# A change to a kernel

A Trainium2 kernel in raw Bass. Each change is traced through the code before it is run; then its result is given, and at the end why.

## The inputs

From the reference program:

~~~python
D_MODEL = 1024
BATCH = 1
SEQ = 512
DEPTH = 2
DEC_BATCH = 1
DEC_SEQ = 32
PAST_LEN = 128
CHUNK = 64
N_EVEN = (DEPTH + 1) // 2
N_ODD = DEPTH // 2
ALPHA = (2 * DEPTH) ** 0.25
BETA = (8 * DEPTH) ** -0.25
LN_EPS = 1e-5
D_MIX = D_MODEL
GLA_HEADS = 4
GLA_DV = D_MIX // 2 // GLA_HEADS
GLA_DK = GLA_DV // 2
GLA_GATE_RANK = 16
GLA_GATE_TAU = 16.0
POOL_GROUPS = 4
POOL_WIDTH = D_MIX // 2
POOL_CH = POOL_WIDTH // POOL_GROUPS
POOL_WINDOWS = (2, 4, 8, 16)
POOL_HIST = 15
D_IN_EVEN = 2 * GLA_HEADS * GLA_DK + 2 * GLA_HEADS * GLA_DV + GLA_GATE_RANK + POOL_WIDTH
MLA_HEADS = 8
MLA_NOPE = 64
MLA_ROPE = 32
MLA_V = 64
MLA_Q_RANK = 256
MLA_KV_RANK = 128
ROPE_THETA = 10000.0
ATTN_Q_BLOCK = 128
MLA_SCALE = (MLA_NOPE + MLA_ROPE) ** -0.5
GMLP_GROUPS = 4
GMLP_WIDTH = D_MIX - MLA_HEADS * MLA_V
GMLP_CH = GMLP_WIDTH // GMLP_GROUPS
GMLP_CHUNK = 128
D_IN_ODD = MLA_Q_RANK + MLA_KV_RANK + MLA_ROPE + 2 * GMLP_WIDTH
N_GROUPS = 4
EXPERTS_PER_GROUP = 8
TOP_K = 2
~~~

The reference program's inputs, by name, type and shape:

~~~text
x_prompt: float32 [1, 512, 1024]
x_sample: float32 [1, 32, 1024]
state_gla: float32 [1, 1, 4, 64, 128]
state_pool: float32 [1, 1, 15, 512]
cache_mla_ckv: float32 [1, 1, 128, 128]
cache_mla_kpe: float32 [1, 1, 128, 32]
w_in_even: float32 [1, 1024, 2064]
w_gate_up: float32 [1, 16, 256]
b_gate: float32 [1, 256]
gla_norm_g: float32 [1, 128]
pool_w: float32 [1, 4, 128, 128]
pool_scale: float32 [1, 512]
w_out_even: float32 [1, 1024, 1024]
w_in_odd: float32 [1, 1024, 1440]
mla_q_norm_g: float32 [1, 256]
mla_w_uq: float32 [1, 256, 768]
mla_kv_norm_g: float32 [1, 128]
mla_w_uk: float32 [1, 128, 512]
mla_w_uv: float32 [1, 128, 512]
gmlp_norm_g: float32 [1, 512]
gmlp_norm_b: float32 [1, 512]
gmlp_ws: float32 [1, 4, 128, 128]
gmlp_bs: float32 [1, 4, 128]
w_out_odd: float32 [1, 1024, 1024]
ln_mix_g: float32 [2, 1024]
ln_mix_b: float32 [2, 1024]
router_group_w: float32 [2, 1024, 4]
router_group_b: float32 [2, 4]
router_expert_w: float32 [2, 1024, 32]
router_expert_b: float32 [2, 32]
expert_w1: float32 [2, 32, 1024, 256]
expert_w3: float32 [2, 32, 1024, 256]
expert_w2: float32 [2, 32, 256, 1024]
ln_ffn_g: float32 [2, 1024]
ln_ffn_b: float32 [2, 1024]
~~~

## The kernel

This version passes the check below. Parts that the changes do not touch are left out, as marked.

~~~python
import concourse.bass as bass
from concourse import mybir
from contextlib import ExitStack
import numpy as np
F32 = mybir.dt.float32
I32 = mybir.dt.int32
U32 = mybir.dt.uint32
ALU = mybir.AluOpType
ACT = mybir.ActivationFunctionType
AX = mybir.AxisListType
P = 128
DM = 1024
KT = DM // P
SEQ, DEC, PAST = 512, 32, 128
TOK = SEQ + DEC
ROWS = [128, 128, 128, 128, 32]
NT = len(ROWS)
DEPTH = 2
ALPHA = float((2 * DEPTH) ** 0.25)
EPS = 1e-5
NE, DE = 32, 256
NG, EPG = 4, 8
SLOTS = 64
OVER = 2 * TOK // SLOTS + 1
MAXB = NE + OVER
EXTRA = [2, 5, 8, 11]
PEELED = 12
BIG = 1e30
HALF = DM // 2
MH, MN, MR, MV = 8, 64, 32, 64
QW, QR = MN + MR, 256
AW, MW = QR + P + MR, 512
SCALE = float((MN + MR) ** -0.5)
GH, GK, GV, GR = 4, 64, 128, 16
# ... lines 35 to 38 left out
def constant_table():
# ... lines 40 to 45 left out
    put(c, "iota", np.tile(np.arange(P)[None, :], (P, 1)))
    put(c, "iota_slot", np.tile((np.arange(P) % SLOTS)[None, :], (P, 1)))
# ... lines 48 to 51 left out
    put(c, "fills", np.tile(np.arange(9)[None, :] * SLOTS, (P, 1)))
    put(c, "pairs", np.tile(np.arange(OVER // 2)[None, :] * 2.0, (P, 1)))
# ... lines 54 to 61 left out
        before = (i[:, None] - P) > (i[None, :] - w)
# ... lines 63 to 84 left out
class Constants:
    def __init__(self, nc, ctx, S, group, name):
        first, width = S.places["group " + group]
        self.places, self.tile = S.places, ctx.enter_context(nc.sbuf_tensor(name, [P, width], F32))
# ... lines 89 to 92 left out
class Stage(ExitStack):
# ... lines 94 to 96 left out
    def sb(self, name, shape, dt=F32):
        return self.enter_context(self.nc.sbuf_tensor(self.prefix + name, shape, dt))
    def sem(self, name):
        self.sems.append(self.nc.alloc_semaphore(self.prefix + "s_" + name))
        return self.sems[-1]
# ... lines 102 to 109 left out
        self.sem, self.n = sem, 0
# ... lines 111 to 158 left out
class Weights(Stage):
    W13, W2 = KT * 2 * DE, 2 * DM
    def __init__(self, nc, S, layer):
        super().__init__(nc, f"w{layer}_")
        self.S, self.layer, self.more = S, layer, None
        self.in13 = [self.sem(f"in13_{j}") for j in range(2 + len(EXTRA))]
        self.in2 = [self.sem(f"in2_{j}") for j in range(2 + len(EXTRA))]
# ... lines 166 to 180 left out
    def load13(self, sp, e, j):
        for i, name in enumerate(("expert_w1", "expert_w3")):
            sp.dma_start(self.w13(j)[:, i, :, :, :], self.S.d[name][self.layer, bass.ds(e, 1), :, :].rearrange("e (h p k) n -> p (e h) k n", h=2, k=4)).then_inc(self.in13[j], 16)
    def load2(self, sp, e, j):
        sp.dma_start(self.w2(j), self.S.d["expert_w2"][self.layer, bass.ds(e, 1), :, :].rearrange("e (p f) n -> p (e f) n", f=2)).then_inc(self.in2[j], 16)
    def load_first(self, sp, places):
        for m in range(PEELED):
            if self.turn[m] == 1 and self.place[m] in places:
                self.load13(sp, m, self.place[m])
                self.load2(sp, m, self.place[m])
def out_products(T, lower, upper, t, catT, wo):
    n = ROWS[t]
    if t < 4:
        for h, bank in enumerate((lower, upper)):
            for k in range(KT):
                mm = T.matmul(bank[0:n, :], catT[:, k, 0:n], wo[:, k, h * HALF:(h + 1) * HALF], start=(k == 0), stop=(k == KT - 1))
    else:
        for k in range(KT):
            for q in range(4):
                mm = T.matmul(lower[DEC * q:DEC * (q + 1), 0:256], catT[:, k, 0:n], wo[:, k, q * 256:(q + 1) * 256], start=(k == 0), stop=(k == KT - 1))
    return mm
def residual(V, lower, upper, t, x_tok, s):
    n = ROWS[t]
    parts = [(lower[0:n, :], HALF), (upper[0:n, :], HALF)] if t < 4 else [(lower[DEC * q:DEC * (q + 1), 0:256], 256) for q in range(4)]
    for i, (y, width) in enumerate(parts):
        cols = slice(i * width, (i + 1) * width)
        ins = V.scalar_tensor_tensor(s[0:n, cols], x_tok[0:n, t, cols], ALPHA, y, ALU.mult, ALU.add)
    return ins
def even_mixer(nc, S, W):
    bank, x_tok, ident = S.bank, S.x_tok, S.ident("ident")
    QK = 2 * GH * GK
    VW = GH * GV
    COLS = [0, QK, QK + VW, QK + 2 * VW + GR]
    GCOL = QK + 2 * VW
    CH = [(0, 64), (64, 128)]
    with Stage(nc, "m0_") as ctx:
        sb, sem = ctx.sb, ctx.sem
        C = Constants(nc, ctx, S, "even", "m0_const")
        w = [S.shared[:, c * KT * 512:(c + 1) * KT * 512].rearrange("p (k n) -> p k n", k=KT) for c in range(4)]
        wg = sb("wg", [P, KT, GR])
        wo = sb("wo", [P, KT, DM])
        xT = sb("xT", [P, KT, TOK])
        gT = sb("gT", [32, TOK])
        wgu = sb("wgu", [GR + 1, GH * GK])
        pw = sb("pw", [P, 4, P])
        pscale = sb("pscale", [P, 4])
        gn = sb("gn", [P, GV])
        hist = sb("hist", [15, 512])
        state = sb("state", [P, 2, 2, GV])
        state_s = sb("state_s", [P, 2, 2, GV])
        qk = sb("qk", [P, 2, QK])
        v = sb("v", [P, 2, VW])
        r = sb("r", [P, 2, VW])
        xp = sb("xp", [P, 3, 512])
        za = sb("za", [P, 256])
        zb = sb("zb", [P, 256])
        la = zb
        bT = sb("bT", [P, 2, P])
        dm_ = sb("dmid", [P, 2, P])
        de = sb("dend", [P, 2, P])
        e1 = sb("e1", [P, 4, 2, P])
        q1 = sb("q1", [P, 2, 2, P])
        k1, k2 = e1[:, 1, :, :], e1[:, 2, :, :]
        q2 = sb("q2", [P, 2, P])
        k2t = sb("k2t", [P, 256])
        sT = sb("sT", [P, GH, P])
        ssq = sb("ssq", [P, GH])
        rs = sb("rs", [P, GH])
        sq = S.shared[:, 4 * KT * 512:4 * KT * 512 + GV]
        co = sb("co", [P, VW])
        er = co
        mixT = sb("mixT", [P, 4, P])
        catT = sb("catT", [P, KT, P])
        s = sb("s", [P, DM])
        ln = Norm(nc, sb, sem, "mix")
        x_in, c_in, g_in, small = sem("x_in"), sem("c_in"), sem("g_in"), sem("small")
        w_in = [sem(f"w_in{c}") for c in range(4)]
        wo_in, st_out = sem("wo_in"), sem("st_out")
        p_xT, a_xT, p_g, a_g = sem("p_xT"), sem("a_xT"), sem("p_g"), sem("a_g")
        p_in, in_sb = sem("p_in"), sem("in_sb")
        p_z, d_la, p_b, d_q, p_s, d_s = sem("p_z"), sem("d_la"), sem("p_b"), sem("d_q"), sem("p_s"), sem("d_s")
        p_k2, a_k2, p_mix, a_mix, p_pool, a_pool = sem("p_k2"), sem("a_k2"), sem("p_mix"), sem("a_mix"), sem("p_pool"), sem("a_pool")
        p_sps, p_oc, d_st, d_o, p_c, a_c = sem("p_sps"), sem("p_oc"), sem("d_st"), sem("d_o"), sem("p_c"), sem("a_c")
        p_y, d_y, a_gate, d_gate, a_exp, d_d, a_sq, d_sq, a_rs = (sem(x) for x in ("p_y", "d_y", "a_gate", "d_gate", "a_exp", "d_d", "a_sq", "d_sq", "a_rs"))
        a_er, d_r, g_r, d_zero = sem("a_er"), sem("d_r"), sem("g_r"), sem("d_zero")
        dch, ach = Chain(sem("d_chain")), Chain(sem("a_chain"))
        NCH = [2, 2, 2, 2, 1]
        CDONE = [0, 2, 4, 6, 8, 9]
        block = ctx.enter_context(nc.Block(no_gpsimd_drain=True))
        D = S.d
        @block.sync
        def _(sp):
            sp.dma_start(x_tok[:, 0:2, :], D["x_prompt"][0, 0:256, :].rearrange("(t p) d -> p t d", p=P)).then_inc(x_in, 16)
            sp.dma_start(S.ident.tile[:], S.ident.source).then_inc(c_in, 16)
            sp.dma_start(x_tok[:, 2:4, :], D["x_prompt"][0, 256:512, :].rearrange("(t p) d -> p t d", p=P)).then_inc(x_in, 16)
            sp.dma_start(x_tok[0:DEC, 4, :], D["x_sample"][0]).then_inc(x_in, 16)
            win = D["w_in_even"][0].rearrange("(k p) n -> p k n", p=P)
            sp.dma_start(wg[:], win[:, :, GCOL:GCOL + GR]).then_inc(g_in, 16)
            for c in range(4):
                sp.dma_start(w[c], win[:, :, COLS[c]:COLS[c] + 512]).then_inc(w_in[c], 16)
            sp.dma_start(wo[:], D["w_out_even"][0].rearrange("(k p) n -> p k n", p=P)).then_inc(wo_in, 16)
            sp.wait_ge(p_in, 4 * NT)
            W.load_first(sp, range(2))
            for t, dst in ((3, S.o["gla_state_prompt"]), (4, S.o["gla_state_sample"])):
                sp.wait_ge(d_st, CDONE[t + 1])
                src = state if t == 3 else state_s
                for h in range(2):
                    sp.dma_start(dst[0, 0].rearrange("(m h) k v -> h k m v", h=2)[h], src[64 * h:64 * h + 64, :, h, :]).then_inc(S.out_done, 16)
            for t in range(NT):
                sp.wait_ge(ln.done, t + 1)
                n = ROWS[t]
                sp.dma_start(S.x_rows.rearrange("(t h) c -> t (h c)", h=2)[t * P:t * P + n, :], x_tok[0:n, t, :]).then_inc(st_out, 16)
            sp.wait_ge(st_out, 16 * NT)
        @block.scalar
        def _(act):
            A = nc.scalar
            def alink(ins):
                act.wait_ge(ach.sem, ach.inc(ins))
            act.dma_start(C.tile[:], C.source).then_inc(small, 16)
            act.dma_start(wgu[0:GR, :], D["w_gate_up"][0]).then_inc(small, 16)
            act.dma_start(wgu[GR:GR + 1, :], D["b_gate"][0:1, :]).then_inc(small, 16)
            act.dma_start(pw[:], D["pool_w"][0].rearrange("g c d -> c g d")).then_inc(small, 16)
            act.dma_start(pscale[:], D["pool_scale"]).then_inc(small, 16)
            act.dma_start(gn[:], D["gla_norm_g"][0:1, :].to_broadcast([P, GV])).then_inc(small, 16)
            act.dma_start(hist[:], D["state_pool"][0, 0]).then_inc(small, 16)
            act.wait_ge(d_zero, 3)
            for h in range(2):
                act.dma_start(state_s[64 * h:64 * h + 64, :, h, :], D["state_gla"][0, 0].rearrange("(m h) k v -> h k m v", h=2)[h]).then_inc(small, 16)
            act.dma_start(ln.g[:], D["ln_mix_g"][0:1, :].to_broadcast([P, DM])).then_inc(small, 16)
            act.dma_start(ln.b[:], D["ln_mix_b"][0:1, :].to_broadcast([P, DM])).then_inc(small, 16)
            for i in range(2 * NT):
                t, h = i // 2, i % 2
                n = ROWS[t]
                act.wait_ge(p_xT, i + 1)
                A.activation(xT[:, 4 * h:4 * h + 4, t * P:t * P + n], bank[i % 4][:].rearrange("p (k n) -> p k n", k=4)[:, :, 0:n], ACT.Copy).then_inc(a_xT, 1)
            act.wait_ge(p_g, 1)
            for h in range(2):
                ins = A.activation(gT[0:GR, h * 272:(h + 1) * 272], bank[4 + h][0:GR, 0:272], ACT.Copy)
            ins.then_inc(a_g, 1)
            def evacuate(t, c):
                n = ROWS[t]
                act.wait_ge(p_in, 4 * t + c + 1)
                if t >= 2:
                    if c == 0:
                        act.wait_ge(p_b, t - 1)
                    elif c == 1:
                        act.wait_ge(p_oc, CDONE[t - 1])
                    elif c == 2:
                        act.wait_ge(d_o, t - 1)
# ... lines 330 to 387 left out
        def _(dve):
            V = nc.vector
# ... lines 390 to 397 left out
            for t, n in enumerate(ROWS):
# ... lines 399 to 455 left out
                dve.wait_ge(p_y, t + 1)
                link(residual(V, bank[2], bank[3], t, x_tok, s))
                dve.sem_inc(d_y, 1)
                ln.vector(dve, t, n, s, x_tok[:, t, :])
        @block.gpsimd
        def _(pool):
            G = nc.gpsimd
            pool.wait_ge(small, 176)
            for t, n in enumerate(ROWS):
                pool.wait_ge(d_r, t + 1)
                G.tensor_tensor(r[0:n, t % 2, :].rearrange("p (h v) -> p h v", h=GH), r[0:n, t % 2, :].rearrange("p (h v) -> p h v", h=GH),
                                gn[0:n, :].unsqueeze(1).to_broadcast([n, GH, GV]), ALU.mult).then_inc(g_r, 1)
                if t >= 3:
                    pool.wait_ge(in_sb, 4 * t + 4)
                    dst = S.o["pool_state_prompt"] if t == 3 else S.o["pool_state_sample"]
                    pool.dma_start(dst[0, 0], xp[n - 15:n, t % 3, :]).then_inc(S.out_pool, 16)
                ln.pool(pool, t, n, s, x_tok[:, t, :])
            pool.wait_ge(ln.done, NT)
            pool.wait_ge(S.out_pool, 32)
        @block.tensor
        def _(pe):
            T = nc.tensor
            pe.wait_ge(c_in, 16)
            for t, n in enumerate(ROWS):
                if t == 0:
                    pe.wait_ge(x_in, 48)
                for h in range(2):
# ... lines 483 to 485 left out
                    for q in range(4):
                        k = 4 * h + q
                        mm = T.transpose(bank[i % 4][:, q * P:q * P + n], x_tok[0:n, t, k * P:(k + 1) * P], ident[0:n, 0:n])
                    mm.then_inc(p_xT, 1)
            pe.wait_ge(a_xT, 2 * NT)
# ... lines 491 to 516 left out
            for t, n in enumerate(ROWS):
# ... lines 518 to 591 left out
                pe.wait_ge(a_c, t + 1)
                pe.wait_ge(wo_in, 16)
                if t >= 1:
                    pe.wait_ge(d_y, t)
                mm = out_products(T, bank[2], bank[3], t, catT, wo)
                mm.then_inc(p_y, 1)
def odd_mixer(nc, S, W):
    bank, x_tok, ident, D = S.bank, S.x_tok, S.ident("ident"), S.d
    KEYS = SEQ + PAST + DEC
    FIRST, FW = [0, AW, AW + MW], [AW, MW, MW]
    KPOS = [0, 128, 256, 384, SEQ + PAST]
    with Stage(nc, "m1_") as ctx:
        sb = ctx.sb
        qT = sb("qT", [P, MH, TOK])
        kT = sb("kT", [P, MH, KEYS])
        val = sb("val", [P, NT + 1, MH * MV])
        u = sb("u", [P, NT, MW])
        with Stage(nc, "m1w_") as wc, ExitStack() as inner:
# ... lines 610 to 617 left out
            combine(nc, S, 0, (xT, load_w))
            pc = inner.enter_context(Stage(nc, "m1p_"))
            pb, sem = pc.sb, pc.sem
            C = Constants(nc, pc, S, "rope", "m1_const")
# ... lines 622 to 655 left out
            dch, ach, gch = Chain(sem("d_chain")), Chain(sem("a_chain")), Chain(sem("g_chain"))
            block = pc.enter_context(nc.Block(no_gpsimd_drain=True))
            @block.sync
            def _(sp):
                for t, n in enumerate(ROWS):
                    sp.wait_ge(d_n, t + 1)
                    sp.wait_ge(d_kpe, t + 1)
                    part = (lambda a: a[0, 0, t * P:t * P + n, :]) if t < 4 else (lambda a: a[0, 0])
                    which = "prompt" if t < 4 else "sample"
                    sp.dma_start(part(S.o["mla_ckv_" + which]), ckvn[0:n, t, :]).then_inc(S.out_done, 16)
                    sp.dma_start(part(S.o["mla_kpe_" + which]), kst[0:n, t, MN:QW]).then_inc(S.out_done, 16)
                sp.wait_ge(g_vn, NT)
                sp.dma_start(S.o["gmlp_v_sample"][0, 0], gv[0:DEC, (NT - 1) % 2, :]).then_inc(S.out_done, 16)
                sp.wait_ge(S.out_done, S.OUT_ODD)
            @block.scalar
            def _(act):
                A = nc.scalar
# ... lines 673 to 750 left out
            def _(dve):
                V = nc.vector
# ... lines 753 to 817 left out
            def _(pool):
                G = nc.gpsimd
                G.memset(qT[QW:P, :, :], 0.0).then_inc(g_zero, 1)
                G.memset(kT[QW:P, :, :], 0.0).then_inc(g_zero, 1)
                pool.wait_ge(g_zero, 2)
                pool.wait_ge(small, 128)
                for t, n in enumerate(ROWS):
                    i = t % 2
                    pool.wait_ge(d_vs, t + 1)
                    pool.wait_ge(gch.sem, gch.inc(G.tensor_tensor(gv[0:n, i, :], gv[0:n, i, :], vg[0:n, :], ALU.mult)))
                    G.tensor_tensor(gv[0:n, i, :], gv[0:n, i, :], vb[0:n, :], ALU.add).then_inc(g_vn, 1)
                pool.wait_ge(g_vn, NT)
            @block.tensor
            def _(pe):
                T = nc.tensor
# ... lines 833 to 892 left out
                        pe.wait_ge(a_qT, t)
                    for h in range(MH):
                        mm = T.transpose(bank[6 + h // 4][0:QW, (h % 4) * P:(h % 4) * P + n], qr[0:n, h, :], ident[0:n, 0:n])
                    mm.then_inc(p_qT, 1)
                pe.wait_ge(cache_in, 32)
                pe.wait_ge(d_val, NT)
                small_transposes(NT, PAST, False)
                pe.wait_ge(d_val, NT + 1)
                pe.wait_ge(in_sb, 3 * NT)
                for i in range(8):
                    pair, part = i // 2, i % 2
                    keys = slice(0, SEQ) if part == 0 else slice(SEQ, KEYS)
                    if i >= 4:
                        pe.wait_ge(a_k, i - 3)
                    if i == 3:
                        pe.wait_ge(d_val, NT + 2)
                    if i == 2:
                        pe.wait_ge(d_gated, NT)
                    T.matmul(bank[i % 4][:, 0:keys.stop - keys.start], wuk[:, pair * P:(pair + 1) * P], ckvT[:, keys], start=True, stop=True).then_inc(p_k, 1)
                pe.wait_ge(a_qT, NT)
                for i, (at, rows) in enumerate([(0, P), (128, P), (256, P), (384, P), (SEQ, PAST), (SEQ + PAST, DEC)]):
                    if i >= 4:
                        pe.wait_ge(d_val, NT + 2 + i - 3)
                    T.matmul(bank[4 + i % 4][0:rows, :], ckvT[:, at:at + rows], wuv[:], start=True, stop=True).then_inc(p_val, 1)
        with Stage(nc, "m1a_") as ac:
            ab, sem = ac.sb, ac.sem
            wo = ab("wo", [P, KT, DM])
            pr = ab("pr", [P, 3, SEQ])
            pT = ab("pT", [P, 4, 4, P])
            mx = ab("mx", [P, 3])
            nb = ab("nb", [P, 3])
            den = ab("den", [P, 3])
            diag = ab("diag", [P, 3, P])
            free = S.shared[:, 2 * (W.W13 + W.W2):]
            catT, s = free[:, 0:KT * P].rearrange("p (k n) -> p k n", k=KT), free[:, KT * P:KT * P + DM]
            ln = Norm(nc, ab, sem, "mix")
            wo_in, ln_in, st_out = sem("wo_in"), sem("ln_in"), sem("st_out")
            p_s, d_nb, a_p, d_den, g_diag, p_pT, d_pT, p_o, a_o, p_c, a_c, p_y, d_y = (
                sem(x) for x in ("p_s", "d_nb", "a_p", "d_den", "g_diag", "p_pT", "d_pT", "p_o", "a_o", "p_c", "a_c", "p_y", "d_y"))
            dch = Chain(sem("d_chain"))
            items = [(t, h) for t in range(NT) for h in range(MH)]
            KB = [[(k, k * P, P) for k in range(t + 1)] for t in range(4)] + [[(4, SEQ, PAST), (5, SEQ + PAST, DEC)]]
            WIDTH = [sum(r for _, _, r in b) for b in KB]
            OUT_AT = 2
            LN_AT = OUT_AT + 2
            N_ITEMS = len(items)
            def tile_before(i, head):
                t, h = items[i]
                return t - 1 if t >= 1 and h == head else None
            block = ac.enter_context(nc.Block(no_gpsimd_drain=True))
            @block.sync
            def _(sp):
                sp.dma_start(wo[:], D["w_out_odd"][0].rearrange("(k p) n -> p k n", p=P)).then_inc(wo_in, 16)
                sp.dma_start(ln.g[:], D["ln_mix_g"][1:2, :].to_broadcast([P, DM])).then_inc(ln_in, 16)
                sp.dma_start(ln.b[:], D["ln_mix_b"][1:2, :].to_broadcast([P, DM])).then_inc(ln_in, 16)
                W.load_first(sp, range(2))
                for t, n in enumerate(ROWS):
                    sp.wait_ge(ln.done, t + 1)
                    sp.dma_start(S.x_rows.rearrange("(t h) c -> t (h c)", h=2)[t * P:t * P + n, :], x_tok[0:n, t, :]).then_inc(st_out, 16)
                sp.wait_ge(st_out, 16 * NT)
            @block.tensor
            def _(pe):
                T = nc.tensor
                def scores(i):
                    t, h = items[i]
                    n, first = ROWS[t], KB[t][0][1]
                    if i >= 3:
                        pe.wait_ge(a_p, i - 2)
                    T.matmul(bank[i % 3][0:n, 0:WIDTH[t]], qT[:, h, t * P:t * P + n], kT[:, h, first:first + WIDTH[t]], start=True, stop=True).then_inc(p_s, 1)
                def turn(i):
                    t, h = items[i]
                    n = ROWS[t]
                    pe.wait_ge(g_diag, i + 1)
                    if i >= 2:
                        pe.wait_ge(d_pT, i - 1)
                    for b, (_, at, rows) in enumerate(KB[t]):
                        mm = T.matmul(bank[3 + i % 2][0:rows, b * P:b * P + n], pr[0:n, i % 3, b * P:b * P + rows], diag[0:n, i % 3, 0:n],
                                      start=(b == 0), stop=(b == len(KB[t]) - 1), skip_group_check=True)
                    mm.then_inc(p_pT, 1)
                def weigh(pair):
                    t, h = items[2 * pair]
                    n = ROWS[t]
                    pe.wait_ge(d_pT, 2 * pair + 2)
                    if h == 0 and t >= 1:
                        pe.wait_ge(a_o, t)
                    for b, (slot, _, rows) in enumerate(KB[t]):
                        for e in range(2):
                            mm = T.matmul(bank[5][MV * e:MV * (e + 1), h // 2 * P:h // 2 * P + n], val[0:rows, slot, (h + e) * MV:(h + e + 1) * MV],
                                          pT[0:rows, (2 * pair + e) % 4, b, 0:n], start=(h == 0 and b == 0), stop=(h == MH - 2 and b == len(KB[t]) - 1),
                                          skip_group_check=True)
                    mm.then_inc(p_o, 1)
                def output(t):
                    n = ROWS[t]
                    if t >= 1:
                        pe.wait_ge(d_y, t)
                    else:
                        pe.wait_ge(wo_in, 16)
                    for k in range(4):
                        mm = T.transpose(bank[6][:, k * P:k * P + n], u[0:n, t, k * P:(k + 1) * P], ident[0:n, 0:n])
                    mm.then_inc(p_c, 1)
                    pe.wait_ge(a_o, t + 1)
                    pe.wait_ge(a_c, t + 1)
                    mm = out_products(T, bank[6], bank[7], t, catT, wo)
                    mm.then_inc(p_y, 1)
                scores(0)
                scores(1)
                for i in range(N_ITEMS):
                    if i + 2 < N_ITEMS:
                        scores(i + 2)
                    if i >= 2 and i % 2 == 0:
                        weigh(i // 2 - 1)
                    turn(i)
                    if tile_before(i, OUT_AT) is not None:
                        output(tile_before(i, OUT_AT))
                weigh(N_ITEMS // 2 - 1)
                output(NT - 1)
            @block.scalar
            def _(act):
                A = nc.scalar
                def heads(t):
                    act.wait_ge(p_o, MH // 2 * (t + 1))
                    if t >= 1:
                        act.wait_ge(p_y, t)
                    n = ROWS[t]
                    A.activation(catT[:, 0:4, 0:n], bank[5][:].rearrange("p (k n) -> p k n", k=4)[:, :, 0:n], ACT.Copy).then_inc(a_o, 1)
                def gated(t):
                    n = ROWS[t]
                    act.wait_ge(p_c, t + 1)
                    A.activation(catT[:, 4:8, 0:n], bank[6][:].rearrange("p (k n) -> p k n", k=4)[:, :, 0:n], ACT.Copy).then_inc(a_c, 1)
                for i, (t, h) in enumerate(items):
                    n = ROWS[t]
                    act.wait_ge(d_nb, i + 1)
                    if i >= 3:
                        act.wait_ge(p_pT, i - 2)
                        act.wait_ge(d_den, i - 2)
                    A.activation(pr[0:n, i % 3, 0:WIDTH[t]], bank[i % 3][0:n, 0:WIDTH[t]], ACT.Exp, bias=nb[0:n, i % 3:i % 3 + 1], scale=SCALE,
                                 accum_out=den[0:n, i % 3:i % 3 + 1]).then_inc(a_p, 1)
                    if tile_before(i, 1) is not None:
                        heads(t - 1)
                    if tile_before(i, OUT_AT) is not None:
                        gated(t - 1)
                    if tile_before(i, LN_AT + 1) is not None:
                        ln.scalar(act, t - 1, ROWS[t - 1])
                heads(NT - 1)
                gated(NT - 1)
                ln.scalar(act, NT - 1, DEC)
            @block.vector
            def _(dve):
                V = nc.vector
                def link(ins):
                    dve.wait_ge(dch.sem, dch.inc(ins))
                def maximum(i):
                    t, h = items[i]
                    n, j = ROWS[t], i % 3
                    dve.wait_ge(p_s, i + 1)
                    if t < 4:
                        link(V.memset(bank[j][0:64, WIDTH[t] - 64:WIDTH[t]], -BIG))
                    if i >= 3:
                        dve.wait_ge(a_p, i - 2)
                    link(V.reduce_max(mx[0:n, j:j + 1], bank[j][0:n, 0:WIDTH[t]], AX.X))
                    V.tensor_scalar(nb[0:n, j:j + 1], mx[0:n, j:j + 1], -SCALE, None, ALU.mult).then_inc(d_nb, 1)
                def denominator(i):
                    n, j = ROWS[items[i][0]], i % 3
                    dve.wait_ge(a_p, i + 1)
                    V.reciprocal(den[0:n, j:j + 1], den[0:n, j:j + 1]).then_inc(d_den, 1)
                def turned(i):
                    t, h = items[i]
                    n = ROWS[t]
                    dve.wait_ge(p_pT, i + 1)
                    if i >= 4:
                        dve.wait_ge(p_o, i // 2 - 1)
                    if t < 4:
                        V.tensor_copy(pT[:, i % 4, 0:t + 1, 0:n], bank[3 + i % 2][:].rearrange("p (b n) -> p b n", b=4)[:, 0:t + 1, 0:n]).then_inc(d_pT, 1)
                    else:
                        V.tensor_copy(pT[:, i % 4, 0, 0:n], bank[3 + i % 2][:, 0:n])
                        V.tensor_copy(pT[0:DEC, i % 4, 1, 0:n], bank[3 + i % 2][0:DEC, P:P + n]).then_inc(d_pT, 1)
                def output(t):
                    n = ROWS[t]
                    dve.wait_ge(p_y, t + 1)
                    if t >= 1:
                        dve.wait_ge(ln.done, t)
                    link(residual(V, bank[6], bank[7], t, x_tok, s))
                    dve.sem_inc(d_y, 1)
                dve.wait_ge(ln_in, 32)
                maximum(0)
                maximum(1)
                denominator(0)
                for i in range(N_ITEMS):
                    t, h = items[i]
                    if tile_before(i, OUT_AT + 1) is not None:
                        output(t - 1)
                    if i + 2 < N_ITEMS:
                        maximum(i + 2)
                    turned(i)
                    if i + 1 < N_ITEMS:
                        denominator(i + 1)
                    if tile_before(i, LN_AT) is not None:
                        ln.statistics(dve, t - 1, ROWS[t - 1], s)
                    if tile_before(i, LN_AT + 1) is not None:
                        ln.centre(dve, t - 1, ROWS[t - 1], s)
                    if tile_before(i, LN_AT + 3) is not None:
                        ln.finish(dve, t - 1, ROWS[t - 1], s, x_tok[:, t - 1, :])
                output(NT - 1)
                ln.vector(dve, NT - 1, DEC, s, x_tok[:, NT - 1, :])
            @block.gpsimd
            def _(pool):
                pool.wait_ge(ln_in, 32)
                for i, (t, h) in enumerate(items):
                    n, j = ROWS[t], i % 3
                    pool.wait_ge(d_den, i + 1)
                    if i >= 3:
                        pool.wait_ge(p_pT, i - 2)
                    nc.gpsimd.tensor_scalar(diag[0:n, j, 0:n], ident[0:n, 0:n], den[0:n, j:j + 1], None, ALU.mult).then_inc(g_diag, 1)
                pool.wait_ge(ln.done, NT)
def moe(nc, S, W):
    bank, x_tok, ident, gates = S.bank, S.x_tok, S.ident("ident"), S.gates
    layer, place, turn = W.layer, W.place, W.turn
    L = f"l{layer}_"
    with Stage(nc, L) as ctx:
        sb = ctx.sb
        W.more = sb("more", [P, len(EXTRA) * (W.W13 + W.W2)])
        meta = sb("meta", [1, 64], I32)
        gidx = sb("gidx", [P, MAXB + 2], I32)
        sidx = sb("sidx", [P, MAXB + 2], I32)
        with Stage(nc, L) as rc:
            rb, rs = rc.sb, rc.sem
            C = Constants(nc, rc, S, "route", L + "const")
            xT = S.shared[:, 2 * (W.W13 + W.W2):2 * (W.W13 + W.W2) + KT * TOK].rearrange("p (k n) -> p k n", k=KT)
            wr = rb("r_w", [P, KT, NG + NE])
            bias = rb("r_b", [P, NG + NE])
            lT = rb("r_lT", [NG + NE, TOK])
            lg = rb("r_lg", [P, NT, NG + NE])
            g8 = rb("r_g8", [P, NT, 8])
            gm = rb("r_gm", [P, NT, 8])
            gi = rb("r_gi", [P, NT, 8], U32)
            gsel = rb("r_gsel", [P, NT])
            pen = rb("r_pen", [P, NT, NG])
            em = rb("r_em", [P, NT, NE])
            ev = rb("r_ev", [P, NT, 8])
            ei = rb("r_ei", [P, NT, 8], U32)
            esel = rb("r_esel", [P, NT, 2])
            ge = rb("r_ge", [P, NT, NG])
            gp = rb("r_gp", [P, NT])
# ... lines 1136 to 1139 left out
            A = rb("r_A", [P, NT, NE])
# ... lines 1141 to 1169 left out
            a_ready, dch = rs("a_ready"), Chain(rs("d_chain"))
            block = rc.enter_context(nc.Block(no_gpsimd_drain=True))
            @block.sync
            def _(sp):
                sp.dma_start(C.tile[:], C.source).then_inc(w_in, 16)
                sp.dma_start(wr[:, :, 0:NG], S.d["router_group_w"][layer].rearrange("(k p) n -> p k n", p=P)).then_inc(w_in, 16)
                sp.dma_start(wr[:, :, NG:], S.d["router_expert_w"][layer].rearrange("(k p) n -> p k n", p=P)).then_inc(w_in, 16)
                sp.dma_start(bias[:, 0:NG], S.d["router_group_b"][layer:layer + 1, :].to_broadcast([P, NG])).then_inc(w_in, 16)
                sp.dma_start(bias[:, NG:], S.d["router_expert_b"][layer:layer + 1, :].to_broadcast([P, NE])).then_inc(w_in, 16)
                W.load_first(sp, range(2, 2 + len(EXTRA)))
            @block.tensor
            def _(pe):
                for t, n in enumerate(ROWS):
                    for h in range(2):
                        i = 2 * t + h
                        if i >= 4:
                            pe.wait_ge(a_xT, i - 3)
                        for q in range(4):
                            k = 4 * h + q
                            mm = nc.tensor.transpose(bank[i % 4][:, q * P:q * P + n], x_tok[0:n, t, k * P:(k + 1) * P], ident[0:n, 0:n])
                        mm.then_inc(p_tr, 1)
                pe.wait_ge(a_xT, 2 * NT)
                pe.wait_ge(w_in, 80)
                for h in range(2):
                    for k in range(KT):
                        mm = nc.tensor.matmul(bank[4 + h][0:NG + NE, 0:TOK // 2], wr[:, k, :], xT[:, k, h * (TOK // 2):(h + 1) * (TOK // 2)],
                                              start=(k == 0), stop=(k == KT - 1))
                    mm.then_inc(p_log, 1)
                pe.wait_ge(d_lT, 2)
                for t, n in enumerate(ROWS):
                    mm = nc.tensor.transpose(bank[6][0:n, t * 36:(t + 1) * 36], lT[:, t * P:t * P + n], ident[0:36, 0:36])
                mm.then_inc(p_lg, 1)
                pe.wait_ge(d_ready, 1)
                nc.tensor.matmul(bank[0][:, 0:NT * NE], C("tri_strict"), A[:].rearrange("p t e -> p (t e)"), start=True, stop=False)
                mm = nc.tensor.matmul(bank[0][:, 0:NT * NE], C("ones"), pre[:, 0:NT, :].rearrange("p t e -> p (t e)"), start=False, stop=True)
                mm = nc.tensor.matmul(bank[1][0:NE, 0:1], pre[:, NT, :], C("ones")[:, 0:1], start=True, stop=True)
                mm.then_inc(p_ready, 1)
                pe.wait_ge(d_ready, 2)
                nc.tensor.matmul(bank[2][:, 0:NE], nblkb[:], C("tri_strict")[0:NE, 0:NE], start=True, stop=True)
                nc.tensor.matmul(bank[3][0:NE, 0:1], C("tri_incl")[0:NE, 0:NE], nblk[:], start=True, stop=True).then_inc(p_ready, 1)
                pe.wait_ge(d_ready, 3)
                nc.tensor.matmul(bank[4][0:1, 0:OVER], C("ones")[0:NE, 0:1], cmpb[:], start=True, stop=True).then_inc(p_ready, 1)
                pe.wait_ge(d_ready, 4)
                for i in range(2 * NT):
                    mm = nc.tensor.matmul(bank[5][:, 0:MAXB], ohp[:, i, :], val[:, i, :], start=(i == 0), stop=(i == 2 * NT - 1))
                mm.then_inc(p_ready, 1)
            @block.scalar
            def _(act):
                for i in range(2 * NT):
                    t, h = i // 2, i % 2
                    n = ROWS[t]
                    act.wait_ge(p_tr, i + 1)
                    nc.scalar.activation(xT[:, 4 * h:4 * h + 4, t * P:t * P + n],
                                         bank[i % 4][:].rearrange("p (k n) -> p k n", k=4)[:, :, 0:n], ACT.Copy).then_inc(a_xT, 1)
                act.wait_ge(a_ready, 1)
                nc.scalar.activation(ge[:], ge[:], ACT.Exp).then_inc(p_lg, 1)
                nc.scalar.activation(ed[:], dv[:], ACT.Exp).then_inc(p_lg, 1)
            @block.vector
            def _(dve):
                V = nc.vector
# ... lines 1230 to 1330 left out
        with Stage(nc, L) as ec:
# ... lines 1332 to 1339 left out
            ysb = eb("e_y", [P, 2, HALF])
            gcur = eb("e_gcur", [P, 2], I32)
            scur = eb("e_scur", [P, 2], I32)
            xg_in = [es(f"xg_in{j}") for j in range(2)]
            y_out = [es(f"y_out{j}") for j in range(2)]
            xT_ps, xT_sb, h_ps, h_up, h_sum = es("xT_ps"), es("xT_sb"), es("h_ps"), es("h_up"), es("h_sum")
            h_sil, hid_sb, hT_ps, hT_sb, y_ps, y_sb = es("h_sil"), es("hid_sb"), es("hT_ps"), es("hT_sb"), es("y_ps"), es("y_sb")
            xg_zero, going, g_cp, s_cp = es("xg_zero"), es("going"), es("g_cp"), es("s_cp")
            block = ec.enter_context(nc.Block(no_gpsimd_drain=True))
            @block.sync
            def _(sp):
                last = {j: j for j in range(2)}
                for m in range(PEELED):
                    if turn[m] > 1:
                        j = place[m]
                        sp.wait_ge(h_ps, last[j] + 1)
                        W.load13(sp, m, j)
                        sp.wait_ge(y_ps, last[j] + 1)
                        W.load2(sp, m, j)
                    if m not in EXTRA:
                        last[place[m]] = m
                def next_load(b, j, done):
                    sp.wait_ge(h_ps, done)
                    e = sp.value_load(meta[0:1, bass.ds(b + j, 1)], min_val=0, max_val=NE - 1)
                    W.load13(sp, e, j)
                    sp.wait_ge(y_ps, done)
                    W.load2(sp, e, j)
                for j in range(2):
                    next_load(PEELED, j, last[j] + 1)
                tail = sp.value_load(meta[0:1, MAXB:MAXB + 1], min_val=NE - 4, max_val=MAXB - 4)
                with sp.Fori(PEELED + 2, tail + 4, 2) as b:
                    for j in range(2):
                        next_load(b, j, b + j - 1)
            @block.gpsimd
            def _(pool):
                tail = pool.value_load(meta[0:1, MAXB:MAXB + 1], min_val=NE - 4, max_val=MAXB - 4)
                nc.gpsimd.memset(xg[:], 0.0).then_inc(xg_zero, 1)
                pool.wait_ge(xg_zero, 1)
                nc.gpsimd.memset(gcur[:], 0).then_inc(xT_ps, 2)
                gather_bound, scatter_bound = pool.to_reg(2 * TOK - 1), pool.to_reg(4 * TOK - 1)
                def gather(b, j):
                    m = b + j
                    pool.wait_ge(xT_ps, m + 1)
                    nc.gpsimd.tensor_copy(gcur[:, j:j + 1], gidx[:, bass.ds(m, 1)]).then_inc(g_cp, 1)
                    pool.wait_ge(g_cp, m + 1)
                    pool.sem_inc(going, 1)
                    nc.gpsimd.indirect_dma_start(
                        out=xg[:, j, :], out_offset=None, in_=S.x_rows,
                        in_offset=bass.IndirectOffsetOnAxis(ap=gcur[:, j:j + 1].bitcast(U32), axis=0),
                        bounds_check=gather_bound, oob_is_err=False).then_inc(xg_in[j], 16)
                def scatter(b, j, first=False):
                    m = b + j
                    if not first:
                        pool.wait_ge(y_out[j], b * 8)
                    nc.gpsimd.tensor_copy(scur[:, j:j + 1], sidx[:, bass.ds(m, 1)]).then_inc(s_cp, 1)
                    pool.wait_ge(s_cp, m + 1)
                    pool.wait_ge(y_sb, m + 3)
                    pool.sem_inc(going, 1)
                    nc.gpsimd.indirect_dma_start(
                        out=S.y_rows, out_offset=bass.IndirectOffsetOnAxis(ap=scur[:, j:j + 1].bitcast(U32), axis=0),
                        in_=ysb[:, j, :], in_offset=None,
                        bounds_check=scatter_bound, oob_is_err=False).then_inc(y_out[j], 16)
                gather(0, 0)
                gather(0, 1)
                gather(2, 0)
                gather(2, 1)
                scatter(0, 0, first=True)
                gather(4, 0)
                scatter(0, 1, first=True)
                with pool.Fori(2, tail, 2) as b:
                    gather(b + 2, 1)
                    scatter(b, 0)
                    gather(b + 4, 0)
                    scatter(b, 1)
                gather(tail + 2, 1)
                scatter(tail, 0)
                scatter(tail, 1)
                for j in range(2):
                    scatter(tail + 2, j)
                for j in range(2):
                    pool.wait_ge(y_out[j], tail * 8 + 32)
# ... lines 1421 to 1481 left out
            def _(act):
                tail = act.value_load(meta[0:1, MAXB:MAXB + 1], min_val=NE - 4, max_val=MAXB - 4)
                def x_copy(b, j):
                    act.wait_ge(xT_ps, b + j + 3)
                    nc.scalar.activation(xTs[:, j, :, :].rearrange("p k n -> p (k n)"), bank[j][:], ACT.Copy).then_inc(xT_sb, 1)
                def hidden(b, j):
                    m = b + j
                    act.wait_ge(h_ps, m + 1)
                    nc.scalar.activation(up[:, j, :], bank[2 + j][SLOTS:P, :], ACT.Copy).then_inc(h_up, 1)
                    act.wait_ge(h_sum, m + 3)
                    nc.scalar.activation(sil[:, j, :], hsum[:, j, 0:DE], ACT.Silu).then_inc(h_sil, 1)
                x_copy(0, 0)
                x_copy(0, 1)
                hidden(0, 0)
                with act.Fori(0, tail + 2, 2) as b:
                    hidden(b, 1)
                    x_copy(b + 2, 0)
                    hidden(b + 2, 0)
                    x_copy(b + 2, 1)
                hidden(tail + 2, 1)
            @block.vector
            def _(dve):
                tail = dve.value_load(meta[0:1, MAXB:MAXB + 1], min_val=NE - 4, max_val=MAXB - 4)
                nc.vector.memset(hsum[:, 0, 0:1], 0.0).then_inc(h_sum, 2)
                nc.vector.memset(ysb[:, 0, 0:1], 0.0).then_inc(y_sb, 2)
                dve.wait_ge(h_sum, 2)
                dve.wait_ge(y_sb, 2)
                def hidden(b, j):
                    m = b + j
                    dve.wait_ge(h_up, m + 1)
                    nc.vector.tensor_tensor(hsum[:, j, :], bank[2 + j][0:SLOTS, :], up[:, j, :], ALU.add).then_inc(h_sum, 1)
                    dve.wait_ge(h_sil, m + 1)
                    nc.vector.tensor_tensor(hid[:, j, :], sil[:, j, :], hsum[:, j, DE:2 * DE], ALU.mult).then_inc(hid_sb, 1)
                def hid_copy(b, j):
                    dve.wait_ge(hT_ps, b + j + 1)
                    nc.vector.tensor_copy(hidT[:, j, :, :].rearrange("p f n -> p (f n)"), bank[4 + j][:, 0:P]).then_inc(hT_sb, 1)
                def y_copy(b, j, first=False):
                    dve.wait_ge(y_ps, b + j + 1)
                    if not first:
                        dve.wait_ge(y_out[j], b * 8)
                    nc.vector.tensor_copy(ysb[:, j, :], bank[6 + j][:]).then_inc(y_sb, 1)
                def pair(b, first=False):
                    hid_copy(b, 0)
                    hidden(b, 1)
                    y_copy(b, 0, first)
                    hid_copy(b, 1)
                    hidden(b + 2, 0)
                    y_copy(b, 1, first)
                hidden(0, 0)
                pair(0, first=True)
                with dve.Fori(2, tail + 2, 2) as b:
                    pair(b)
                hid_copy(tail + 2, 0)
                hidden(tail + 2, 1)
                y_copy(tail + 2, 0)
                hid_copy(tail + 2, 1)
                y_copy(tail + 2, 1)
def combine(nc, S, layer, turned=None):
    bank, x_tok, ident, gates = S.bank, S.x_tok, S.ident("ident"), S.gates
    with Stage(nc, f"c{layer}_") as cc:
        cb, cs = cc.sb, cc.sem
# ... lines 1543 to 1546 left out
        ln_w, summed, first, p_xT, a_xT = cs("ln_w"), cs("summed"), cs("first"), cs("p_xT"), cs("a_xT")
        block = cc.enter_context(nc.Block(no_gpsimd_drain=True))
        @block.sync
        def _(sp):
            for t, n in enumerate(ROWS):
                if t >= 3:
                    sp.wait_ge(summed, t - 2)
                sp.dma_start(yin[0:n, t % 3, :, :], S.y_pairs[t * P:t * P + n, :, :]).then_inc(y_in[t % 3], 16)
                if t == 0:
                    sp.dma_start(ln.g[:], S.d["ln_ffn_g"][layer:layer + 1, :].to_broadcast([P, DM])).then_inc(ln_w, 16)
                    sp.dma_start(ln.b[:], S.d["ln_ffn_b"][layer:layer + 1, :].to_broadcast([P, DM])).then_inc(ln_w, 16)
            if turned:
                turned[1](sp)
            if layer == DEPTH - 1:
                for t, n in enumerate(ROWS):
                    sp.wait_ge(ln.done, t + 1)
                    dst = S.o["y_prompt"][0, t * P:t * P + n, :] if t < 4 else S.o["y_sample"][0, :, :]
                    sp.dma_start(dst, x_tok[0:n, t, :]).then_inc(S.out_done, 16)
        @block.scalar
        def _(act):
            A = nc.scalar
            def weigh(t):
                n = ROWS[t]
                act.wait_ge(y_in[t % 3], 16 * (t // 3 + 1))
                if t >= 2:
                    act.wait_ge(ln.done, t - 1)
                A.activation(s[0:n, t % 2, :], yin[0:n, t % 3, 0, :], ACT.Copy, scale=gates[0:n, t, 0:1]).then_inc(first, 1)
            def turn(t):
                n = ROWS[t]
                for h in range(2):
                    act.wait_ge(p_xT, 2 * t + h + 1)
                    A.activation(turned[0][:, 4 * h:4 * h + 4, t * P:t * P + n],
                                 bank[(2 * t + h) % 4][:].rearrange("p (k n) -> p k n", k=4)[:, :, 0:n], ACT.Copy).then_inc(a_xT, 1)
            weigh(0)
            weigh(1)
            for t, n in enumerate(ROWS):
                ln.scalar(act, t, n)
                if turned and t >= 1:
                    turn(t - 1)
                if t + 2 < NT:
                    weigh(t + 2)
            if turned:
                turn(NT - 1)
        @block.vector
        def _(dve):
            V = nc.vector
            for t, n in enumerate(ROWS):
                src = s[0:n, t % 2, :]
                dve.wait_ge(y_in[t % 3], 16 * (t // 3 + 1))
                dve.wait_ge(first, t + 1)
                ln.link(dve, V.scalar_tensor_tensor(src, yin[0:n, t % 3, 1, :], gates[0:n, t, 1:2], src, ALU.mult, ALU.add))
                dve.sem_inc(summed, 1)
                ln.link(dve, V.scalar_tensor_tensor(src, x_tok[0:n, t, :], ALPHA, src, ALU.mult, ALU.add))
                if t == 0:
                    dve.wait_ge(ln_w, 32)
                ln.vector(dve, t, n, s[:, t % 2, :], x_tok[:, t, :])
        @block.gpsimd
        def _(pool):
            pool.wait_ge(ln_w, 32)
            for t, n in enumerate(ROWS):
                ln.pool(pool, t, n, s[:, t % 2, :], x_tok[:, t, :])
            pool.wait_ge(ln.done, NT)
        @block.tensor
        def _(pe):
            if turned:
                for t, n in enumerate(ROWS):
                    pe.wait_ge(ln.done, t + 1)
                    for h in range(2):
                        i = 2 * t + h
                        if i >= 4:
                            pe.wait_ge(a_xT, i - 3)
                        for q in range(4):
                            k = 4 * h + q
                            mm = nc.tensor.transpose(bank[i % 4][:, q * P:q * P + n], x_tok[0:n, t, k * P:(k + 1) * P], ident[0:n, 0:n])
                        mm.then_inc(p_xT, 1)
def stream_step(nc, d, o, places):
    with ExitStack() as ctx:
        S = State()
        S.d, S.o, S.places = d, o, places
        S.x_tok = ctx.enter_context(nc.sbuf_tensor("x_tok", [P, NT, DM], F32))
        S.ident = Constants(nc, ctx, S, "all", "ident")
        S.bank = [ctx.enter_context(nc.psum_tensor(f"bank{i}", [P, 512], F32)) for i in range(8)]
        S.shared = ctx.enter_context(nc.sbuf_tensor("shared", [P, max(4 * KT * 512, 2 * (Weights.W13 + Weights.W2) + KT * TOK)], F32))
        S.gates = ctx.enter_context(nc.sbuf_tensor("gates", [P, NT, 2], F32))
        S.out_done = ctx.enter_context(nc.semaphore("out_done"))
        S.out_pool = ctx.enter_context(nc.semaphore("out_pool"))
        S.x_rows = nc.dram_tensor("x_rows", [2 * TOK, HALF], F32, kind="Internal").ap()
        S.y_rows = nc.dram_tensor("y_rows", [4 * TOK, HALF], F32, kind="Internal").ap()
        S.y_pairs = S.y_rows.rearrange("(t k h) c -> t k (h c)", k=2, h=2)
        S.OUT_ODD = 16 * (4 + 2 * NT + 1)
        with Weights(nc, S, 0) as W:
            even_mixer(nc, S, W)
            moe(nc, S, W)
        with Weights(nc, S, 1) as W:
            odd_mixer(nc, S, W)
            moe(nc, S, W)
            combine(nc, S, 1)
        with nc.Block(no_gpsimd_drain=True) as block:
            @block.sync
            def _(sp):
                sp.wait_ge(S.out_done, S.OUT_ODD + 16 * NT)
                sp.wait_ge(S.out_pool, 32)
class State:
    pass
_OUTS = [("y_prompt", (1, SEQ, DM)), ("y_sample", (1, DEC, DM)),
         ("gla_state_prompt", (1, 1, GH, GK, GV)), ("gla_state_sample", (1, 1, GH, GK, GV)),
         ("pool_state_prompt", (1, 1, 15, 512)), ("pool_state_sample", (1, 1, 15, 512)),
         ("mla_ckv_prompt", (1, 1, SEQ, P)), ("mla_ckv_sample", (1, 1, DEC, P)),
         ("mla_kpe_prompt", (1, 1, SEQ, MR)), ("mla_kpe_sample", (1, 1, DEC, MR)),
         ("gmlp_v_sample", (1, 1, DEC, MW))]
def kernel(**inputs):
    import numpy as _np
    import concourse.bacc as _bacc
    from concourse import mybir as _mybir
    from concourse.bass_utils import run_bass_kernel_spmd as _run
    table, places = constant_table()
    laid = {name: _np.ascontiguousarray(a) for name, a in inputs.items()}
    laid["pool_scale"] = _np.ascontiguousarray(_np.asarray(inputs["pool_scale"]).reshape(4, P).T)
    laid["gmlp_bs"] = _np.ascontiguousarray(_np.asarray(inputs["gmlp_bs"])[0].T)
    laid["constants"] = table
    nc = _bacc.Bacc("TRN2", target_bir_lowering=False, num_devices=1)
    arrays, d, o = {}, {}, {}
    for name, a in laid.items():
        arrays[f"in_{name}"] = a
        d[name] = nc.dram_tensor(f"in_{name}", a.shape, _mybir.dt.from_np(a.dtype), kind="ExternalInput").ap()
    for name, shape in _OUTS:
        o[name] = nc.dram_tensor(f"out_{name}", shape, F32, kind="ExternalOutput").ap()
# ... lines 1674 to 1677 left out
~~~

## The check

Each version is built for the chip and then run in the instruction-level simulator with its race detector on. The run must end, and the outputs must be finite and agree with the reference within bounds. A version can fail by a data race, a semaphore race, a deadlock, NaN or inf, wrong values, a read of memory that it has not written, or a refusal by the build. The simulator fills memory that was never written with NaN and refuses most reads of bytes that still belong to an earlier tile.

## Change 1, to the kernel above

~~~diff
--- before.py
+++ after.py
@@ -255,7 +255,7 @@
         ln = Norm(nc, sb, sem, "mix")
         x_in, c_in, g_in, small = sem("x_in"), sem("c_in"), sem("g_in"), sem("small")
         w_in = [sem(f"w_in{c}") for c in range(4)]
-        wo_in, st_out = sem("wo_in"), sem("st_out")
+        wo_in = sem("wo_in")
         p_xT, a_xT, p_g, a_g = sem("p_xT"), sem("a_xT"), sem("p_g"), sem("a_g")
         p_in, in_sb = sem("p_in"), sem("in_sb")
         p_z, d_la, p_b, d_q, p_s, d_s = sem("p_z"), sem("d_la"), sem("p_b"), sem("d_q"), sem("p_s"), sem("d_s")
@@ -289,8 +289,8 @@
             for t in range(NT):
                 sp.wait_ge(ln.done, t + 1)
                 n = ROWS[t]
-                sp.dma_start(S.x_rows.rearrange("(t h) c -> t (h c)", h=2)[t * P:t * P + n, :], x_tok[0:n, t, :]).then_inc(st_out, 16)
-            sp.wait_ge(st_out, 16 * NT)
+                sp.dma_start(S.x_rows.rearrange("(t h) c -> t (h c)", h=2)[t * P:t * P + n, :], x_tok[0:n, t, :]).then_inc(S.x_stored, 16)
+            sp.wait_ge(S.out_done, 64)
         @block.scalar
         def _(act):
             A = nc.scalar
@@ -926,7 +926,7 @@
             free = S.shared[:, 2 * (W.W13 + W.W2):]
             catT, s = free[:, 0:KT * P].rearrange("p (k n) -> p k n", k=KT), free[:, KT * P:KT * P + DM]
             ln = Norm(nc, ab, sem, "mix")
-            wo_in, ln_in, st_out = sem("wo_in"), sem("ln_in"), sem("st_out")
+            wo_in, ln_in = sem("wo_in"), sem("ln_in")
             p_s, d_nb, a_p, d_den, g_diag, p_pT, d_pT, p_o, a_o, p_c, a_c, p_y, d_y = (
                 sem(x) for x in ("p_s", "d_nb", "a_p", "d_den", "g_diag", "p_pT", "d_pT", "p_o", "a_o", "p_c", "a_c", "p_y", "d_y"))
             dch = Chain(sem("d_chain"))
@@ -942,14 +942,13 @@
             block = ac.enter_context(nc.Block(no_gpsimd_drain=True))
             @block.sync
             def _(sp):
-                sp.dma_start(wo[:], D["w_out_odd"][0].rearrange("(k p) n -> p k n", p=P)).then_inc(wo_in, 16)
                 sp.dma_start(ln.g[:], D["ln_mix_g"][1:2, :].to_broadcast([P, DM])).then_inc(ln_in, 16)
                 sp.dma_start(ln.b[:], D["ln_mix_b"][1:2, :].to_broadcast([P, DM])).then_inc(ln_in, 16)
+                sp.dma_start(wo[:], D["w_out_odd"][0].rearrange("(k p) n -> p k n", p=P)).then_inc(wo_in, 16)
                 W.load_first(sp, range(2))
                 for t, n in enumerate(ROWS):
                     sp.wait_ge(ln.done, t + 1)
-                    sp.dma_start(S.x_rows.rearrange("(t h) c -> t (h c)", h=2)[t * P:t * P + n, :], x_tok[0:n, t, :]).then_inc(st_out, 16)
-                sp.wait_ge(st_out, 16 * NT)
+                    sp.dma_start(S.x_rows.rearrange("(t h) c -> t (h c)", h=2)[t * P:t * P + n, :], x_tok[0:n, t, :]).then_inc(S.x_stored, 16)
             @block.tensor
             def _(pe):
                 T = nc.tensor
@@ -1073,7 +1072,6 @@
                         dve.wait_ge(ln.done, t)
                     link(residual(V, bank[6], bank[7], t, x_tok, s))
                     dve.sem_inc(d_y, 1)
-                dve.wait_ge(ln_in, 32)
                 maximum(0)
                 maximum(1)
                 denominator(0)
@@ -1089,6 +1087,8 @@
                     if tile_before(i, LN_AT) is not None:
                         ln.statistics(dve, t - 1, ROWS[t - 1], s)
                     if tile_before(i, LN_AT + 1) is not None:
+                        if t == 1:
+                            dve.wait_ge(ln_in, 32)
                         ln.centre(dve, t - 1, ROWS[t - 1], s)
                     if tile_before(i, LN_AT + 3) is not None:
                         ln.finish(dve, t - 1, ROWS[t - 1], s, x_tok[:, t - 1, :])
@@ -1096,7 +1096,6 @@
                 ln.vector(dve, NT - 1, DEC, s, x_tok[:, NT - 1, :])
             @block.gpsimd
             def _(pool):
-                pool.wait_ge(ln_in, 32)
                 for i, (t, h) in enumerate(items):
                     n, j = ROWS[t], i % 3
                     pool.wait_ge(d_den, i + 1)
@@ -1373,6 +1372,7 @@
             @block.gpsimd
             def _(pool):
                 tail = pool.value_load(meta[0:1, MAXB:MAXB + 1], min_val=NE - 4, max_val=MAXB - 4)
+                pool.wait_ge(S.x_stored, 16 * NT * (layer + 1))
                 nc.gpsimd.memset(xg[:], 0.0).then_inc(xg_zero, 1)
                 pool.wait_ge(xg_zero, 1)
                 nc.gpsimd.memset(gcur[:], 0).then_inc(xT_ps, 2)
@@ -1629,6 +1629,7 @@
         S.shared = ctx.enter_context(nc.sbuf_tensor("shared", [P, max(4 * KT * 512, 2 * (Weights.W13 + Weights.W2) + KT * TOK)], F32))
         S.gates = ctx.enter_context(nc.sbuf_tensor("gates", [P, NT, 2], F32))
         S.out_done = ctx.enter_context(nc.semaphore("out_done"))
+        S.x_stored = ctx.enter_context(nc.semaphore("x_stored"))
         S.out_pool = ctx.enter_context(nc.semaphore("out_pool"))
         S.x_rows = nc.dram_tensor("x_rows", [2 * TOK, HALF], F32, kind="Internal").ap()
         S.y_rows = nc.dram_tensor("y_rows", [4 * TOK, HALF], F32, kind="Internal").ap()
~~~

### Trace

1. Hunks in order.
 - Even mixer: `st_out` is dropped from the names.
 - Even sync: the five `x_rows` stores now raise `S.x_stored`. The closing wait becomes `sp.wait_ge(S.out_done, 64)`.
 - Odd attention: `st_out` is dropped.
 - Odd attention sync: the `wo` load moves behind the two norm loads, the five stores raise `S.x_stored`, and the closing wait goes.
 - Odd attention vector: `wait_ge(ln_in, 32)` moves from the start to just before `ln.centre`, under `t == 1`.
 - Odd attention gpsimd: its `ln_in` wait goes.
 - Expert gpsimd: adds `pool.wait_ge(S.x_stored, 16 * NT * (layer + 1))` before the memset of `xg`.
 - `stream_step`: allocates `x_stored` beside `out_done`.

2. Counts on `x_stored`. The even loop runs t = 0..4, so 5 stores of 16 give 80. Layer 0 waits for 16*5*1 = 80. The odd loop adds 80, giving 160, and layer 1 waits for 16*5*2 = 160. Each wait asks for the full total of everything issued by then. The Trainium skill's DMA page warns that two DMAs in flight on one semaphore can meet a partial threshold early. No partial threshold is used here: 80 needs every engine of all five stores. Could an odd store's increment help meet the layer 0 wait? Odd stores are issued two blocks after the layer 0 expert block has ended, and that block's gpsimd stream contains the wait. So no. The semaphore belongs to `stream_step`, not to a Stage, so a Stage's exit (partly left out) does not list it in `self.sems`.

3. Who reads `x_rows` before the stores land? The printed readers are the gathers, `in_=S.x_rows`, all issued by gpsimd after the new wait in the same queue. `gather(0, 0)` follows the `x_stored` wait, the memset and the `g_cp` wait. The full count means all data has landed, so the DRAM read is ordered after the write for layer 0 and layer 1 alike.

4. Who overwrites `x_tok` while a store still reads it? The stores may now be in flight through routing. Printed routing code reads `x_tok` in the transposes (`nc.tensor.transpose(bank[i % 4]..., x_tok...)`) and does not write it. Reads beside reads of `x_tok` are harmless here. The vector lines of routing are left out, but the diff does not show them touching `x_tok`. The next printed writer is `combine`, through `ln.pool(..., x_tok[:, t, :])` and `ln.vector(..., x_tok[:, t, :])`. It stands in a later block than the expert block, whose gpsimd stream has passed the wait for 80 (or 160). Closed by that wait plus the block end.

5. Do odd stores overwrite `x_rows` while layer 0 gathers read them? Each gather raises `xg_in[j]`. The tensor lines that consume it are left out, but the scatters' chain is printed: `pool.wait_ge(y_sb, m + 3)` for the last m = tail + 3 and the final `y_out` waits at `tail * 8 + 32`. Those outputs derive from the gathered rows. The change does not alter this chain, and a block boundary follows it.

6. What did the removed `st_out` wait protect besides the stores? In the even mixer `state` and `state_s` are Stage tensors read by output DMAs. Loop t = 3, 4 with h = 0, 1 gives 4 DMAs of 16 on `S.out_done`, which is 64. The new wait asks for 64, so all four reads finish before the Stage memory is reused. No other printed line raises `out_done` before the odd mixer; pool state goes to `out_pool`. `OUT_ODD` = 16*(4+10+1) = 240 still counts these 64 plus 160 plus 16, with the later final total 320. The threshold of 64 is not met by mixed increments: odd increments start only after the even block ends.

7. Removed closing wait in the odd attention. The stores' source is `x_tok`, which outlives the Stage, and their destination is DRAM. `catT` and `s` live in `S.shared` and are reused as routing `xT`, but the stores read neither. The `wo` and norm loads have their own waiters: `pe.wait_ge(wo_in, 16)` in `output(0)`, and `ln_in` on vector. No DMA into or out of that Stage's own memory is left unwaited by the change. The `load_first` loads go into `S.shared` and keep their own semaphores.

8. The `wo` reorder. All three loads are issued unconditionally by SP without an intervening wait, and each keeps its own semaphore. Issue order decides only timing. `output(0)` still waits for `wo_in` at 16 and later tiles follow it on the same queue.

9. The moved `ln_in` wait. `tile_before(i, 5)` is non-None at h = 5 with t >= 1. First hit: i = 13, (1, 5), where t == 1 holds, so the wait runs once before the first `centre`. Middle hit: i = 21, t = 2, no wait, but vector has already passed it. Last: t = 4, then `ln.vector` for tile 4 after the loop. `finish` first runs at h = 7, i = 15, after the wait. Before it, at i = 12, `ln.statistics` runs on `s`; its body is left out, and its printed arguments name `s` and no gain. `ln.scalar` on ACT runs at h = 5 as well; its body is also left out. Does either read `ln.g` or `ln.b`? The printed lines do not show it. The split names put gain and bias at `centre` and `finish`, so no failure can be shown here.

10. Does the earlier vector code depend on `ln_in` for something else? `maximum(0)` waits `p_s`, and `denominator(0)` waits `a_p`. Neither touches `ln.g` or `ln.b`. `output(0)` at h = 3 uses `ALPHA`, `x_tok`, banks 6 and 7, and `s`. On gpsimd, `tensor_scalar` reads `ident` and `den` after `d_den`, writes `diag`, and never calls `ln.pool`. Its operands are SBUF. `ident` was loaded and waited for in the even mixer.

11. Could the new gpsimd wait hang? Its five stores per layer were issued by SP before the previous block ended, each after `ln.done`, so they complete without help from the expert block. Tensor waits for `xT_ps`'s companions downstream only. SP's `out_done` wait of 64 likewise follows its own already issued DMAs.

12. Space and semaphores. No tile grows. One persistent semaphore replaces two Stage ones; the even mixer's total is unchanged, and later Stages carry one more than before. The full count cannot be formed, but growth is one.

13. Weighing. The riskiest new access is the gather of `x_rows` with stores now outliving their block, closed by the full-total wait at 80 and 160. The other is norm gain use before `ln_in`, closed by the wait ahead of the first `centre`, apart from unseen bodies. No printed line leads to a failure, so the forecast is a pass.

Verdict before the run: it passes the check (chance of passing: 91 in 100).

### Result

The version passed the check.

## Why change 1 passed

A near version failed with a data race:

~~~text
RaceCondition: Single-core race (core 0)
WRITE(l0_more) without proper synchronization with prior op READ(m0_state_s) that updates out_done to 48, but this WRITE only waited on out_done >= 0. Both are SDMA packets (numbered per (queue, engine) ring, over the whole run, in the order their producers registered them): prior is packets on HWDGE queue of SP (qSPDynamicHW) engines 0,1,2,3,4,5,6,7,8,9,10,11,12,13,14,15 (#18 on engine 0); current is packets on HWDGE queue of SP (qSPDynamicHW) engines 0,1,2,3,4,5,6,7,8,9,10,11,12,13,14,15 (#38 on engine 0): the two DMAs spray these bytes over their engines differently (or the simulator does n [cut]
[cut]
~~~

From that version to this one:

~~~diff
--- before.py
+++ after.py
@@ -291,4 +291,5 @@
                 n = ROWS[t]
                 sp.dma_start(S.x_rows.rearrange("(t h) c -> t (h c)", h=2)[t * P:t * P + n, :], x_tok[0:n, t, :]).then_inc(S.x_stored, 16)
+            sp.wait_ge(S.out_done, 64)
         @block.scalar
         def _(act):
~~~

The easiest place to break was the end of the even mixer. The four state DMAs read `src[64 * h:64 * h + 64, :, h, :]`, from `state` and `state_s`, which are `Stage` tensors. Once that Stage ends, its SBUF bytes can go to the next one.

In `moe`, `W.more = sb("more", ...)` is allocated, and the routing block's SP runs `W.load_first(sp, range(2, 2 + len(EXTRA)))`, which prints no wait before its DMAs. Dropping `st_out` also drops SP's closing wait, and the `x_stored` wait on gpsimd comes only in the expert block, later than those loads.

The line that holds is `sp.wait_ge(S.out_done, 64)`: two states times two halves at 16 each is 64, so all four reads have landed before SP leaves the block.

The near version differs by that line alone. Its message names WRITE(l0_more) against READ(m0_state_s) "that updates out_done to 48", with the write having waited only on `out_done >= 0`. 48 is the third of the four DMAs, the first half of `state_s`. Both are on SP's HWDGE queue. The rule comes from the message and the Trainium skill's DMA page: one queue does not order a later DMA's write behind an earlier one's read when the two DMAs spray these bytes over their engines differently; a wait on the completion semaphore does.

On a chip. No chip run of this version is shown, and a pass in the simulator leaves that open.

The trace in hindsight. The forecast was right. Step 6 decided it: four state DMAs, 64, waited before the Stage memory is reused; it did not name `l0_more` as the next owner. Recounted: 80 and 160 on `x_stored`, 240 for `OUT_ODD`, 320 final, first `centre` at i = 13 and first `finish` at i = 15 all hold.

Step 12 is partly false, in "later Stages carry one more than before". The odd attention Stage also drops its `st_out`, so its total is unchanged, as the even mixer's is. Step 8's "each keeps its own semaphore" is false of the two norm loads, which share `ln_in`; no harm follows, because the wait asks for their full total of 32.

Step 9 rested on left-out bodies (`statistics`, `scalar`, `centre`), steps 4 and 5 partly on left-out vector and tensor lines. The pass settles, for the simulator, the doubt over the gain and bias reads before `ln_in`.

To carry over. When a closing wait at the end of a stage is dropped or moved, list every DMA that still reads that stage's own SBUF, and check that a full-count wait that covers it precedes the next stage's loads, even those from the same queue where, as in the message, the two DMAs spray these bytes over their engines differently.
